# Re-spacing the SBUF placement of the split activation operands (h, mix, u), y and relu by small byte offsets

A Trainium2 kernel in raw Bass, reviewed for correctness before it was run.

## The reference

~~~python
import jax, jax.numpy as jnp
from jax import lax
import numpy as np
D_MODEL = 1024
BATCH = 1
SEQ = 512
DEPTH = 2
MLA_HEADS = 8
MLA_Q_LORA = 256
MLA_KV_LORA = 128
MLA_NOPE = 64
MLA_ROPE = 32
MLA_V = 64
SWA_HEADS = 8
SWA_KV_HEADS = 2
SWA_HEAD_DIM = 64
SWA_WINDOW = 128
SB_HEADS = 8
SB_HEAD_DIM = 64
D_FF = 4 * D_MODEL
BLOCK = 128
ROPE_THETA = 10000.0
EPS = 1e-6
N_BRANCHES = 3
MIX_A = MLA_HEADS * MLA_V
MIX_B = SWA_HEADS * SWA_HEAD_DIM
MIX_C = SB_HEADS * SB_HEAD_DIM
SPLIT_SIZES = (
    MLA_Q_LORA, MLA_KV_LORA, MLA_ROPE,
    SWA_HEADS * SWA_HEAD_DIM, SWA_KV_HEADS * SWA_HEAD_DIM, SWA_KV_HEADS * SWA_HEAD_DIM,
    SB_HEADS * SB_HEAD_DIM, SB_HEADS * SB_HEAD_DIM, SB_HEADS * SB_HEAD_DIM,
    N_BRANCHES * D_MODEL,
)
IN_WIDTH = sum(SPLIT_SIZES)
SPLIT_POINTS = [int(v) for v in np.cumsum(SPLIT_SIZES)[:-1]]
kernel_name = "hybrid_mla_swa_sinks_stickbreak_gated"
def rms_norm(x, g):
    xf = x.astype(jnp.float32)
    y = xf * lax.rsqrt(jnp.mean(xf * xf, axis=-1, keepdims=True) + EPS)
    return (y * g.astype(jnp.float32)).astype(x.dtype)
def rope(x, positions):
    d = x.shape[-1]
    inv = 1.0 / (ROPE_THETA ** (jnp.arange(0, d, 2, dtype=jnp.float32) / d))
    ang = positions.astype(jnp.float32)[..., None] * inv
    cos = jnp.cos(ang)[:, :, None, :]
    sin = jnp.sin(ang)[:, :, None, :]
    xf = x.astype(jnp.float32)
    x1, x2 = xf[..., : d // 2], xf[..., d // 2:]
    return jnp.concatenate([x1 * cos - x2 * sin, x2 * cos + x1 * sin], axis=-1).astype(x.dtype)
def to_blocks(t):
    b, s = t.shape[:2]
    return jnp.moveaxis(t.reshape(b, s // BLOCK, BLOCK, *t.shape[2:]), 1, 0)
def from_blocks(t):
    t = jnp.moveaxis(t, 0, 1)
    return t.reshape(t.shape[0], t.shape[1] * t.shape[2], *t.shape[3:])
def mla_branch(c_q, c_kv, k_rope, positions, g_q_lat, g_kv_lat, w_uq, w_ukv):
    B, S, _ = c_q.shape
    q = (rms_norm(c_q, g_q_lat) @ w_uq).reshape(B, S, MLA_HEADS, MLA_NOPE + MLA_ROPE)
    q_nope = q[..., :MLA_NOPE]
    q_pe = rope(q[..., MLA_NOPE:], positions)
    kv = (rms_norm(c_kv, g_kv_lat) @ w_ukv).reshape(B, S, MLA_HEADS, MLA_NOPE + MLA_V)
    k_nope, v = kv[..., :MLA_NOPE], kv[..., MLA_NOPE:]
    k_pe = rope(k_rope[:, :, None, :], positions)[:, :, 0]
    scale = (MLA_NOPE + MLA_ROPE) ** -0.5
    key_pos = jnp.arange(S)
    def block(args):
        qn, qp, i = args
        s = (jnp.einsum('bqhd,bkhd->bhqk', qn, k_nope, preferred_element_type=jnp.float32)
             + jnp.einsum('bqhd,bkd->bhqk', qp, k_pe, preferred_element_type=jnp.float32)) * scale
        q_pos = i * BLOCK + jnp.arange(BLOCK)
        s = jnp.where(key_pos[None, :] <= q_pos[:, None], s, -jnp.inf)
        p = jax.nn.softmax(s, axis=-1).astype(v.dtype)
        return jnp.einsum('bhqk,bkhd->bqhd', p, v)
    out = lax.map(block, (to_blocks(q_nope), to_blocks(q_pe), jnp.arange(S // BLOCK)))
    return from_blocks(out).reshape(B, S, MIX_A)
def swa_branch(q, k, v, positions, sinks):
    B, S, _ = q.shape
    G = SWA_HEADS // SWA_KV_HEADS
    n = S // BLOCK
    q = rope(q.reshape(B, S, SWA_HEADS, SWA_HEAD_DIM), positions)
    k = rope(k.reshape(B, S, SWA_KV_HEADS, SWA_HEAD_DIM), positions)
    v = v.reshape(B, S, SWA_KV_HEADS, SWA_HEAD_DIM)
    qb = q.reshape(B, n, BLOCK, SWA_KV_HEADS, G, SWA_HEAD_DIM)
    def band(t):
        tb = t.reshape(B, n, BLOCK, *t.shape[2:])
        prev = jnp.pad(tb, ((0, 0), (1, 0), (0, 0), (0, 0), (0, 0)))[:, :-1]
        return jnp.concatenate([prev, tb], axis=2)
    kb, vb = band(k), band(v)
    s = jnp.einsum('bnqkgd,bnskd->bnkgqs', qb, kb, preferred_element_type=jnp.float32) * SWA_HEAD_DIM ** -0.5
    qi = jnp.arange(BLOCK)[:, None] + BLOCK
    si = jnp.arange(2 * BLOCK)[None, :]
    diff = qi - si
    valid = (diff >= 0) & (diff < SWA_WINDOW)
    blk = jnp.arange(n)
    valid = valid[None] & ((blk[:, None, None] > 0) | (si[None] >= BLOCK))
    s = jnp.where(valid[None, :, None, None], s, -jnp.inf)
    sink = sinks.astype(jnp.float32).reshape(SWA_KV_HEADS, G)[None, None, :, :, None, None]
    m = jnp.maximum(jnp.max(s, axis=-1, keepdims=True), sink)
    p = jnp.exp(s - m)
    p = (p / (jnp.sum(p, axis=-1, keepdims=True) + jnp.exp(sink - m))).astype(v.dtype)
    o = jnp.einsum('bnkgqs,bnskd->bnqkgd', p, vb)
    return o.reshape(B, S, MIX_B)
def stick_breaking_branch(q, k, v):
    B, S, _ = q.shape
    q = q.reshape(B, S, SB_HEADS, SB_HEAD_DIM)
    k = k.reshape(B, S, SB_HEADS, SB_HEAD_DIM)
    v = v.reshape(B, S, SB_HEADS, SB_HEAD_DIM)
    scale = SB_HEAD_DIM ** -0.5
    key_pos = jnp.arange(S)
    def block(args):
        qb, i = args
        z = jnp.einsum('bqhd,bkhd->bhqk', qb, k, preferred_element_type=jnp.float32) * scale
        q_pos = i * BLOCK + jnp.arange(BLOCK)
        before = key_pos[None, :] < q_pos[:, None]
        log_1m_beta = jnp.where(before, jax.nn.log_sigmoid(-z), 0.0)
        tail = lax.cumsum(log_1m_beta, axis=3, reverse=True) - log_1m_beta
        a = jnp.where(before, jnp.exp(jax.nn.log_sigmoid(z) + tail), 0.0).astype(v.dtype)
        return jnp.einsum('bhqk,bkhd->bqhd', a, v)
    out = lax.map(block, (to_blocks(q), jnp.arange(S // BLOCK)))
    return from_blocks(out).reshape(B, S, MIX_C)
def hybrid_layer(x, positions, g_mix_pre, w_in, b_gate, g_q_lat, g_kv_lat, w_uq, w_ukv, swa_sinks,
                 w_o_mla, w_o_swa, w_o_sb, w_out, g_mix_post, g_mlp_pre, w_up, w_down, g_mlp_post):
    B, S, D = x.shape
    h = rms_norm(x, g_mix_pre)
    proj = h @ w_in
    (c_q, c_kv, k_rope, q_swa, k_swa, v_swa, q_sb, k_sb, v_sb, gate_logits) = jnp.split(proj, SPLIT_POINTS, axis=-1)
    o_a = mla_branch(c_q, c_kv, k_rope, positions, g_q_lat, g_kv_lat, w_uq, w_ukv) @ w_o_mla
    o_b = swa_branch(q_swa, k_swa, v_swa, positions, swa_sinks) @ w_o_swa
    o_c = stick_breaking_branch(q_sb, k_sb, v_sb) @ w_o_sb
    gates = jax.nn.sigmoid((gate_logits + b_gate).astype(jnp.float32)).astype(x.dtype)
    gates = gates.reshape(B, S, N_BRANCHES, D)
    mixed = gates[:, :, 0] * o_a + gates[:, :, 1] * o_b + gates[:, :, 2] * o_c
    x = x + rms_norm(mixed @ w_out, g_mix_post)
    h = rms_norm(x, g_mlp_pre)
    u = jnp.square(jax.nn.relu(h @ w_up))
    return x + rms_norm(u @ w_down, g_mlp_post)
def setup_inputs(seed: int = 0) -> dict:
    key = jax.random.key(seed)
    ks = jax.random.split(key, 24)
    f32 = jnp.float32
    def dense(k, fan_in, fan_out):
        return jax.random.normal(k, (DEPTH, fan_in, fan_out), f32) * fan_in ** -0.5
    def gain(k, n):
        return 1.0 + 0.05 * jax.random.normal(k, (DEPTH, n), f32)
    x = jax.random.normal(ks[0], (BATCH, SEQ, D_MODEL), f32)
    start = jax.random.randint(ks[1], (BATCH, 1), 0, 1024, dtype=jnp.int32)
    positions = start + jnp.arange(SEQ, dtype=jnp.int32)[None, :]
    return {
        "x": x,
        "positions": positions,
        "g_mix_pre": gain(ks[2], D_MODEL),
        "w_in": dense(ks[3], D_MODEL, IN_WIDTH),
        "b_gate": 0.02 * jax.random.normal(ks[4], (DEPTH, N_BRANCHES * D_MODEL), f32),
        "g_q_lat": gain(ks[5], MLA_Q_LORA),
        "g_kv_lat": gain(ks[6], MLA_KV_LORA),
        "w_uq": dense(ks[7], MLA_Q_LORA, MLA_HEADS * (MLA_NOPE + MLA_ROPE)),
        "w_ukv": dense(ks[8], MLA_KV_LORA, MLA_HEADS * (MLA_NOPE + MLA_V)),
        "swa_sinks": 0.5 * jax.random.normal(ks[9], (DEPTH, SWA_HEADS), f32),
        "w_o_mla": dense(ks[10], MIX_A, D_MODEL),
        "w_o_swa": dense(ks[11], MIX_B, D_MODEL),
        "w_o_sb": dense(ks[12], MIX_C, D_MODEL),
        "w_out": dense(ks[13], D_MODEL, D_MODEL),
        "g_mix_post": gain(ks[14], D_MODEL),
        "g_mlp_pre": gain(ks[15], D_MODEL),
        "w_up": dense(ks[16], D_MODEL, D_FF),
        "w_down": dense(ks[17], D_FF, D_MODEL),
        "g_mlp_post": gain(ks[18], D_MODEL),
    }
def reference(x, positions, g_mix_pre, w_in, b_gate, g_q_lat, g_kv_lat, w_uq, w_ukv, swa_sinks,
              w_o_mla, w_o_swa, w_o_sb, w_out, g_mix_post, g_mlp_pre, w_up, w_down, g_mlp_post):
    for l in range(DEPTH):
        x = hybrid_layer(x, positions, g_mix_pre[l], w_in[l], b_gate[l], g_q_lat[l], g_kv_lat[l],
                         w_uq[l], w_ukv[l], swa_sinks[l], w_o_mla[l], w_o_swa[l], w_o_sb[l], w_out[l],
                         g_mix_post[l], g_mlp_pre[l], w_up[l], w_down[l], g_mlp_post[l])
    return x
_drawn_inputs = setup_inputs
def setup_inputs(seed=0):
    import zlib
    import numpy as np
    out = dict(_drawn_inputs(seed))
    spreads = {}
    factors = {'b_gate': 7.508, 'g_q_lat': 5.988, 'g_kv_lat': 3.084, 'swa_sinks': 7.632}
    for name, (base, spread) in spreads.items():
        noise = np.random.default_rng([zlib.crc32(name.encode()), seed]).standard_normal(out[name].shape)
        drawn = base * np.exp(spread * noise) if base else spread * noise
        out[name] = __import__('jax').numpy.asarray(drawn.astype(out[name].dtype))
    for name, factor in factors.items():
        out[name] = (out[name] * factor).astype(out[name].dtype)
    return out
~~~

## The kernel before

This version passed the check below.

Parts that the change does not touch are left out, as marked.

~~~python
from contextlib import ExitStack
import concourse.bass as bass
import numpy as np
from concourse import mybir
ALU = mybir.AluOpType
ACT = mybir.ActivationFunctionType
F32 = mybir.dt.float32
F32R = mybir.dt.float32r
I32 = mybir.dt.int32
P = 128
DEPTH, D, SEQ = 2, 1024, 512
HEADS, HEAD = 8, 64
ROPE_DIM, Q_LORA, KV_LORA = 32, 256, 128
D_FF = 4096
WINDOW = 128
EPS = 1e-6
THETA = 10000.0
EPS_ROW = EPS * 1024 / 128
KT = D // P
NB = SEQ // P
PAIRS = HEADS // 2
CH = KT * P
GROUPS = D_FF // D
RING = 4
LINE = 64
ROW = SEQ * 4
HALF = 5
ALL, HALF_A, HALF_B = slice(0, SEQ), slice(0, SEQ // 2), slice(SEQ // 2, SEQ)
HALVES = (HALF_A, HALF_B)
def order():
    def mla(h, kinds):
        return [((kind, h), ("mla", h)) for kind in kinds]
    def own(*name):
        return [(name, name)]
    def turned(*name):
        return [(name, None)]
    def o(b, t):
        return [(("o", b, t), ("o", b, t // 2))]
    seq = [e for i in range(4) for e in own("latent", i)]
    seq += own("gate", 0, 0) + own("gate", 0, 1)
    for h in range(HEADS):
        seq += mla(h, ("mla_q", "mla_k") if h % 2 == 0 else ("mla_q",))
        if h == 0:
            seq += [(("mla_v", j), ("mla_v",)) for j in range(NB)]
        elif h + 1 < HEADS:
            seq += own("gate", 0, h + 1)
    seq += own("swa_k") + own("swa_vt") + own("swa_q", 0) + turned("swa_v") + own("swa_q", 1) + own("swa_q", 2)
    for t, name in enumerate((("swa_q", 3), ("stick", 0, 0), ("stick", 0, 1), ("stick_vt", 0))):
        seq += o(0, 2 * t) + o(0, 2 * t + 1) + own(*name)
    for p in range(PAIRS):
        more = p + 1 < PAIRS
        seq += own("stick", p + 1, 0) if more else own("gate", 2, 0)
        seq += turned("stick", 0, 2) if p == 0 else []
        seq += own("stick", p + 1, 1) if more else own("gate", 2, 1)
        seq += (own("stick_vt", p + 1) if more else own("gate", 2, 2)) + own("gate", 1, 2 * p)
        seq += (turned("stick", p + 1, 2) if more else own("gate", 2, 3)) + own("gate", 1, 2 * p + 1)
        seq += o(1, 2 * p) + o(1, 2 * p + 1)
    for t in range(0, KT, 2):
        seq += (own("gate", 2, t) + own("gate", 2, t + 1) if t > 3 else []) + o(2, t) + o(2, t + 1)
    def halved(*name):
        return [e for t in range(HALF) for e in own(*name, t)] \
            + [((*name, t, h), (*name, t)) for h in range(2) for t in range(HALF, KT)]
    seq += halved("out")
    seq += [e for t in range(KT) for e in own("up", 0, t)]
    for g in range(GROUPS):
        if g + 1 < GROUPS:
            seq += [e for t in range(KT) for e in own("up", g + 1, t)]
        seq += [e for t in range(KT) for e in own("down", g, t)] if g + 1 < GROUPS else halved("down", g)
    return seq
ORDER = order()
T = {tile: k for k, (tile, _) in enumerate(ORDER)}
TILES = len(T)
C = {}
for _, _chunk in ORDER:
    if _chunk and _chunk not in C:
        C[_chunk] = len(C)
CHUNKS = len(C)
LAST = [max(T[tile] for tile, chunk in ORDER if chunk and C[chunk] == c) for c in range(CHUNKS)]
SIDE_CHUNKS = [l * CHUNKS + C[name] for l in range(DEPTH) for name in (("latent", 0), ("latent", 1), ("up", 0, 0), ("up", 0, 1))
               if l or name[0] == "up"]
FETCHED = []
for gc in range(3, DEPTH * CHUNKS):
    if gc not in SIDE_CHUNKS:
        FETCHED.append(gc)
    if gc + KT // 2 in SIDE_CHUNKS:
        FETCHED.append(gc + KT // 2)
IN_RING = [gc for gc in range(DEPTH * CHUNKS) if gc not in SIDE_CHUNKS]
RING_AT = {gc: n for n, gc in enumerate(IN_RING)}
WIDTH = [4 * P if name == ("mla_v",) else (3 - name[1] % 2) * P if name[0] == "mla" else CH for name in C]
OUT_CHUNKS = [C["out", t] for t in range(KT)]
SIDE = [("latent", 2), ("up", 0, 2)]
LAST_HALF = [("out", KT - 1, 1), ("down", GROUPS - 1, KT - 1, 1)]
FIRST = [(0, 1), (1, 2), (2, 4), (4, 8)]
APART = [("mla_k", 0)] + [("mla_v", j) for j in range(NB - 1)]
G = {tile: k for k, tile in enumerate(tile for tile in T if tile not in SIDE + LAST_HALF + APART)}
V_PRE, V_GATE, V_Q, V_KV, V_POST, V_MPRE, V_MPOST, V_SINK = 0, 8, 32, 34, 35, 43, 51, 59
VECS = V_SINK + HEADS
IDENT, SWAP, NEG_TRI, NEG_ONE, ONE, MASK_CAUSAL, MASK_PREV, MASK_STRICT, NEG_PART, TRI01 = range(10)
N_CONST = 10 * P
TRIG = 4 * 4
PI_BELOW = 3.1415925
BIG = 1e30
TWO_PI = float(2 * np.pi)
def pi_parts():
    left, parts = 2 * np.pi, []
    for _ in range(3):
        e = 2.0 ** (7 - np.floor(np.log2(left)))
        part = np.floor(left * e) / e
        parts.append(float(part))
        left -= part
    return parts + [float(left)]
CAUSAL = [(0, 0, 512, 0, 0), (1, 128, 384, 1, 0), (3, 384, 128, 1, 384), (2, 256, 256, 2, 0)]
BANDED = [(0, 0, 256, 0, 0), (1, 128, 256, 0, 256), (2, 256, 256, 1, 0), (3, 384, 128, 1, 256)]
CAUSAL_COLS, BANDED_COLS = 1280, 896
POST, MPRE, MPOST = range(3)
SQUARES = 2 * KT - HALF
SQUARED_AT = (0, SQUARES, SQUARES + KT)
SUMMED_AT = (0, SQUARES - 2, SQUARES - 2 + KT - 1)
SUM_OF = {(POST, 0): 3, (POST, 1): 4, (MPRE, 0): 5, (MPOST, 0): 6, (MPOST, 1): 7}
SUMS_PRIOR = (0, 5, 6)
assert WINDOW == P, "a block sees itself and the one before it"
class Signal:
    def __init__(self, sem, per, now):
        self.sem, self.per, self.now = sem, per, now
    def __call__(self, n):
        return self.sem, self.per * self.now[0] + n
def trunk(nc, A_x, A_pos, A_w, A_vec, A_const, A_trig, A_first, out):
    x_spill = nc.dram_tensor("x_spill", (P, KT, SEQ), F32).ap()
    now = [0]
    with ExitStack() as ctx:
        at = [nc.sbuf_base + (-nc.sbuf_base) % LINE]
        def place(name, shape, dt, offset=None):
            size = int(np.prod(shape[1:])) * 4
            if offset is None:
                offset = at[0]
                at[0] += size + (-size) % LINE
            return nc.alloc_sbuf_tensor_at(name, shape, dt, offset=offset)
        def sem(name):
            return ctx.enter_context(nc.semaphore(name))
        tri01 = place("tri01", [P, P], F32)
        vec_all = place("vec_all", [P, DEPTH * VECS], F32)
        trig = place("trig", [P, TRIG], F32)
        b_less = place("b_less", [P, DEPTH * KT], F32)
        at[0] += -at[0] % ROW
        h_hi, h_lo = (place(n, [P, KT, SEQ], F32R) for n in ("h_hi", "h_lo"))
        ring = at[0]
        raw = place("raw", [P, RING, CH], F32)
        w_lo = place("w_lo", [P, RING, CH], F32R, ring)
        w_hi = place("w_hi", [P, RING, CH], F32R)
        tab = place("tab", [P, 4, SEQ], F32)
        cst = place("cst", [P, 9, P], F32R)
        rstd_x = place("rstd_x", [P, SEQ], F32)
        tmp = place("tmp", [P, SEQ], F32)
        def vec(i, rows=slice(0, P), layer=None):
            col = (now[0] if layer is None else layer) * VECS + i
            return vec_all[rows, col:col + 1]
        def less_b(i):
            col = now[0] * KT + i
            return b_less[:, col:col + 1]
        r1 = at[0]
        at[0] += 49152
        o_hi = [place("o_hi0", [P, PAIRS, SEQ], F32R, r1)]
        o_lo = [place("o_lo0", [P, PAIRS, SEQ], F32R, r1 + 8192)]
        side_raw = place("side_raw", [P, 2, CH], F32, r1 + 8192)
        side_lo = place("side_lo", [P, 2, CH], F32R, r1 + 8192)
        side_hi = place("side_hi", [P, 2, CH], F32R, r1 + 24576)
        mix = place("mix", [P, KT, SEQ], F32, r1 + 32768)
        u_hi = [place("u_hi0", [P, KT, SEQ], F32R, r1)]
        u_lo = [place("u_lo0", [P, KT, SEQ], F32R, r1 + 16384)]
        y = place("y", [P, KT, SEQ], F32, r1 + 32768)
        r2 = at[0]
        at[0] += 36864
        x_home = at[0]
        x = place("x", [P, KT, SEQ], F32)
        cqn_hi = place("cqn_hi", [P, 2, SEQ], F32R, r2)
        cqn_lo = place("cqn_lo", [P, 2, SEQ], F32R, r2 + 4096)
        ckn_hi = place("ckn_hi", [P, SEQ], F32R, r2 + 8192)
        ckn_lo = place("ckn_lo", [P, SEQ], F32R, r2 + 10240)
        mq_hi = place("mq_hi", [P, 2, SEQ], F32R, r2 + 12288)
        mq_lo = place("mq_lo", [P, 2, SEQ], F32R, r2 + 16384)
        mk_hi = place("mk_hi", [P, 2, SEQ], F32R, r2 + 20480)
        mk_lo = place("mk_lo", [P, 2, SEQ], F32R, r2 + 24576)
        mv_hi = place("mv_hi", [P, NB, PAIRS, 3, HEAD], F32R, r2 + 28672)
        mv_lo = place("mv_lo", [P, NB, PAIRS, 3, HEAD], F32R, r2 + 28672 + 12288)
        o_hi.append(place("o_hi1", [P, PAIRS, SEQ], F32R, x_home))
        o_lo.append(place("o_lo1", [P, PAIRS, SEQ], F32R, x_home + 8192))
        wq_hi = place("wq_hi", [P, PAIRS, SEQ], F32R, r2)
        wq_lo = place("wq_lo", [P, PAIRS, SEQ], F32R, r2 + 8192)
        wk_hi = place("wk_hi", [P, SEQ], F32R, r2 + 16384)
        wk_lo = place("wk_lo", [P, SEQ], F32R, r2 + 18432)
        wv_hi = place("wv_hi", [P, NB, 2, P], F32R, r2 + 20480)
        wv_lo = place("wv_lo", [P, NB, 2, P], F32R, r2 + 24576)
        sb_hi = [place(f"sb_hi{s}", [P, 2, SEQ], F32R, r2 + 12288 * s) for s in range(2)]
        sb_lo = [place(f"sb_lo{s}", [P, 2, SEQ], F32R, r2 + 12288 * s + 4096) for s in range(2)]
        sb_v = [place(f"sb_v{s}", [P, NB, 2, P], F32R, r2 + 12288 * s + 8192) for s in range(2)]
        sb0_hi = place("sb0_hi", [P, 2, SEQ], F32R, r2 + 28672)
        sb0_lo = place("sb0_lo", [P, 2, SEQ], F32R, r2 + 28672 + 4096)
        gate2 = place("gate2", [P, 4, SEQ], F32, r2)
        vt = [place("vt0", [P, SEQ], F32, r2 + 16384), place("vt1", [P, SEQ], F32, r2 + 34816)]
        sp_hi = place("sp_hi", [P, CAUSAL_COLS], F32R, r2 + 24576)
        sp_lo = place("sp_lo", [P, CAUSAL_COLS], F32R, r2 + 24576 + 5120)
        mix_hi = place("mix_hi", [P, KT, SEQ], F32R, r2)
        mix_lo = place("mix_lo", [P, KT, SEQ], F32R, r2 + 16384)
        u_hi.append(place("u_hi1", [P, KT, SEQ], F32R, r2))
        u_lo.append(place("u_lo1", [P, KT, SEQ], F32R, r2 + 16384))
        xsq = place("xsq", [P, KT, SEQ], F32, r2)
        csq = place("csq", [P, 3, SEQ], F32, r2 + 16384)
        rs02, rst2, rstd2 = (place(n, [P, 2, SEQ], F32, r1 + 4096 * i)
                             for i, n in enumerate(("rs02", "rst2", "rstd2")))
        cst_f = place("cst_f", [P, N_CONST], F32, r1)
        pos_i = place("pos_i", [P, SEQ], I32, r1 + 16384 + 14336)
        r3 = at[0]
        at[0] += 24576
        s_f = place("s_f", [P, CAUSAL_COLS], F32, r3)
        p_hi = place("p_hi", [P, CAUSAL_COLS], F32R, r3 + 5120)
        p_lo = place("p_lo", [P, CAUSAL_COLS], F32R, r3 + 10240)
        fb = [place("fb0", [P, CAUSAL_COLS], F32, r3), place("fb1", [P, CAUSAL_COLS], F32, r3 + 15360)]
        mx = place("mx", [P, SEQ], F32R, r3 + 15360)
        mxr = place("mxr", [P, SEQ], F32R, r3 + 17408)
        bs_f = [place(f"bs_f{s}", [P, BANDED_COLS], F32, r3 + 16896 * s) for s in range(2)]
        bp_hi = place("bp_hi", [P, BANDED_COLS], F32R, r3 + 3584)
        bp_lo = place("bp_lo", [P, BANDED_COLS], F32R, r3 + 7168)
        bmx = [place("bmx0", [P, SEQ], F32R, r1 + 16384 + 14336), place("bmx1", [P, SEQ], F32R, r3 + 10752)]
        bmxr = [place(f"bmxr{s}", [P, SEQ], F32R, r3 + 12800 + 2048 * s) for s in range(2)]
        of = place("of", [P, SEQ], F32, r3 + 20480)
        dn = place("dn", [P, SEQ], F32, r3 + 22528)
        sq = place("sq", [P, 2, SEQ], F32, r3)
        acc = place("acc", [P, SEQ], F32, r3 + 4096)
        rs0 = place("rs0", [P, SEQ], F32, r3 + 8192)
        rst = place("rst", [P, SEQ], F32, r3 + 10240)
        rstd = place("rstd", [P, SEQ], F32, r3 + 12288)
        rsq = place("rsq", [P, SEQ], F32, r3 + 14336)
        hf = place("hf", [P, 3, SEQ], F32, r3 + 16384)
        gate = place("gate", [P, 2, SEQ], F32, r3 + 20480)
        relu = place("relu", [P, 2, SEQ], F32, r2 + 32768)
        usq = place("usq", [P, 2, SEQ], F32, r3 + 18432)
        cf = place("cf", [P, 3, SEQ], F32, r1 + 16384)
        ra = place("ra", [P, SEQ], F32, r1 + 16384 + 6144)
        rb = place("rb", [P, SEQ], F32, r1 + 16384 + 8192)
        rp_hi = place("rp_hi", [P, SEQ], F32R, r1 + 16384 + 10240)
        rp_lo = place("rp_lo", [P, SEQ], F32R, r1 + 16384 + 12288)
        later_f = place("later_f", [P, 768], F32, r1 + 24576)
        later_hi = place("later_hi", [P, 640], F32R, r1 + 24576 + 3072)
        later_lo = place("later_lo", [P, 640], F32R, r1 + 24576 + 5632)
        tables = [place(f"tt{i}", [P, SEQ], F32, r1 + 16384 + (10240, 12288, 2048)[i]) for i in range(3)]
        cos_r, sin_r = cf[:, 1, :], cf[:, 2, :]
        COS, SIN, QPE = (tab[:, i, :] for i in range(3))
        mqf = place("mqf", [P, SEQ], F32, r1 + 16384 + 14336)
        bank = [ctx.enter_context(nc.psum_tensor(f"bank{i}", [P, SEQ], F32)) for i in range(8)]
        proj, score = bank[0:2], bank[2:5]
        pv_bank, rot_bank, norm_bank = bank[6], bank[7], bank[7]
        side_bank = bank[3]
        band = [[bank[2], bank[3]], [bank[4], bank[5]]]
        stick = [[(bank[2], 0), (bank[3], 0), (bank[4], 0)], [(bank[5], 0), (bank[7], 0), (bank[4], 256)]]
        STICK_COLS = (512, 512, 256)
        vec_loaded, angles_loaded, const_loaded = sem("vec_loaded"), sem("angles_loaded"), sem("const_loaded")
        x_loaded = [sem(f"x_loaded{t}") for t in range(KT)]
        first_loaded = [sem(f"first_loaded{i}") for i in range(len(FIRST))]
        first_hi, first_lo = sem("first_hi"), sem("first_lo")
        ones_set, warmed = sem("ones_set"), sem("array_warmed")
        const_set = sem("const_set")
        angle_set = sem("angle_set")
        stored = sem("stored")
        spilled = sem("x_spilled")
        setup_act, setup_dve = sem("setup_act"), sem("setup_dve")
        loaded = [sem(f"loaded{s}") for s in range(RING)]
        side_loaded = [sem(f"side_loaded{s}") for s in range(2)]
        free = [sem(f"tile_free{b}") for b in range(2)]
        def signal(name, per):
            return Signal(sem(name), per, now)
        whi = signal("w_hi_ready", CHUNKS)
        wlo = signal("w_lo_ready", CHUNKS)
        full = signal("tile_full", TILES)
        side_free = signal("side_free", 2)
        half_free = signal("last_half_free", 2)
        x_sq = signal("x_squared", 8)
        x_sum = signal("x_summed", 3)
        c_sq = signal("latent_squared", 3)
        c_sum = signal("latent_summed", 3)
        squared = signal("squared", 2 * SQUARES + KT)
        summed = signal("summed", 2 * (SQUARES - 2) + KT - 1)
        sum_all = signal("sum_all", 8)
        rs_guess = signal("rs_guess", 16)
        rs_square = signal("rs_square", 8)
        rs_step = signal("rs_step", 16)
        hf_set = signal("latent_scaled", 3)
        lat_h = signal("latent_hi_ready", 3)
        lat_l = signal("latent_lo_ready", 3)
        hhi = signal("h_hi_ready", 32)
        hlo = signal("h_lo_ready", 32)
        scaled_y = signal("scaled_y", 16)
        res = signal("residual", 16)
        rsq_set = signal("rsq_set", 1)
        y_rsq = signal("y_rsq", 8)
        kr_part = signal("kr_part", 1)
        kr_sum = signal("kr_sum", 1)
        kr_hi = signal("kr_hi", 2)
        kr_lo = signal("kr_lo", 2)
        mq_f = signal("mla_q_f", 8)
        mq_h = signal("mla_q_hi", 8)
        mq_l = signal("mla_q_lo", 8)
        mk_h = signal("mla_k_hi", 8)
        mk_l = signal("mla_k_lo", 4)
        mv_h = signal("mla_v_hi", 4)
        mv_l = signal("mla_v_lo", 4)
        mk_free = signal("first_key_out", 1)
        mv_ones = signal("mla_v_ones", 2)
        trig_r = signal("trig_scaled", 2)
        rp_h = signal("rope_in_hi", 5)
        rp_l = signal("rope_in_lo", 5)
        rot = signal("rotated", 5)
        rot_used = signal("rot_used", 5)
        rp_sum = signal("rope_sum", 5)
        rpo_h = signal("rope_out_hi", 5)
        rpo_l = signal("rope_out_lo", 5)
        wv_h = signal("swa_v_hi", 1)
        wv_ones = signal("swa_v_ones", 2)
        sbh = signal("sb_in_hi", 12)
        sbl = signal("sb_in_lo", 8)
        score_full = signal("score_full", 60)
        shared_half = signal("shared_half", 4)
        shift = signal("score_shifted", 40)
        mx_step = signal("max_step", 64)
        mx_all = signal("max_all", 16)
        p_exp = signal("p_exp", 40)
        p_h = signal("p_hi_ready", 24)
        p_l = signal("p_lo_ready", 24)
        pv_full = signal("pv_full", 24)
        pv_free = signal("pv_free", 24)
        sink_e = signal("sink_exp", 8)
        den = signal("denominator", 8)
        den_inv = signal("den_inv", 32)
        o_h = signal("o_hi_ready", 8)
        o_l = signal("o_lo_ready", 8)
        z_min = signal("z_min", 24)
        z_exp = signal("z_exp", 8)
        z_ln = signal("z_ln", 8)
        z_max = signal("z_max", 24)
        z_mask = signal("z_mask", 32)
        sp_h = signal("sp_hi_ready", 8)
        sp_l = signal("sp_lo_ready", 8)
        later_sum = signal("later_sum", 24)
        later_h = signal("later_hi_ready", 8)
        later_l = signal("later_lo_ready", 8)
        tail_full = signal("tail_full", 24)
        a_exp = signal("a_exp", 24)
        sbo_part = signal("sb_o_part", 8)
        sbo = signal("sb_o_set", 8)
        sbo_h = signal("sb_o_hi", 4)
        sbo_l = signal("sb_o_lo", 4)
        mix_add = signal("mix_add", 16)
        mix_gate = signal("mix_gate", 8)
        gate_set = signal("gate_set", 8)
        gate_c = signal("gate_c", 8)
        gate_step = signal("gate_step", 16)
        bias_less = sem("bias_negated")
        mix_h = signal("mix_hi_ready", 8)
        mix_l = signal("mix_lo_ready", 8)
        u_h = signal("u_hi_ready", 32)
        u_s = signal("u_squared", 32)
        u_l = signal("u_lo_ready", 32)
        def banks_of(n):
            return 3 * n if n < HEADS else 2 * n + HEADS
        def chunk_of(name):
            return C[name] if name in C else C[name[:-1]]
        def tiles_of(*name):
            return [(t, 0, (*name, t)) for t in range(HALF)] \
                + [(t, h, (*name, t, h)) for h in range(2) for t in range(HALF, KT)]
        def cols_of(t, h):
            return HALVES[h] if t >= HALF else ALL
        def square_of(j, t, h):
            return (t, ALL) if j == MPRE else (t + h * (KT - HALF), cols_of(t, h))
        def gathered(e):
            return 0 if e == 0 else e + 1 if e < KT - 1 else e
        def sum_bank(h):
            return pv_bank if h else norm_bank
        def slot(name):
            if name in SIDE:
                return 2, 2 * now[0] + SIDE.index(name)
            if name in LAST_HALF:
                return 3, 2 * now[0] + LAST_HALF.index(name)
            g = now[0] * len(G) + G[name]
            return g % 2, g // 2
        def tile_bank(name):
            return (proj + [side_bank, bank[4]])[slot(name)[0]]
        def k_bank(h):
            return tile_bank(("mla_k", h)) if h else bank[4]
        def k_freed(h):
            return freed(("mla_k", h)) if h else mk_free(1)
        def v_bank(j):
            return (bank[5], bank[7], pv_bank, tile_bank(("mla_v", NB - 1)))[j]
        def freed(name):
            b, n = slot(name)
            return (free + [side_free.sem, half_free.sem])[b], n + 1
        def free_of(name):
            return freed(name)[0]
        def chunk_at(c):
            return RING_AT[now[0] * CHUNKS + c] % RING
        def chunk_in(gc, ring_buffer, side_buffer):
            if gc in RING_AT:
                return ring_buffer[:, RING_AT[gc] % RING, :]
            return side_buffer[:, SIDE_CHUNKS.index(gc) % 2, :]
        def landed(gc):
            if gc in RING_AT:
                n = RING_AT[gc]
                return loaded[n % RING], 16 * (n // RING + (n % RING == 3))
            n = SIDE_CHUNKS.index(gc)
            return side_loaded[n % 2], 16 * (n // 2 + 1)
        def first(buffer, i):
            a, b = FIRST[i]
            return buffer[:, 0:3, :].rearrange("p s k -> p (s k)")[:, 3 * P * a:3 * P * b]
        def vt_at(p):
            return vt[1][:, :] if p else cf[:, 0, :]
        def gated_at(b, t):
            return gate2[:, t, :] if b == 2 and t < 4 else gate[:, t % 2, :]
        def stick_in_hi(p, i):
            return sb0_hi[:, i, :] if p == 0 and i < 2 else sb_hi[p % 2][:, i, :]
        def stick_in_lo(p, i):
            return sb0_lo[:, i, :] if p == 0 and i < 2 else sb_lo[p % 2][:, i, :]
        with nc.Block() as block:
            @block.sync
            def _(sp):
                sp.dma_start(vec_all[:, :], A_vec).then_inc(vec_loaded, 16)
                for t in range(KT):
                    sp.dma_start(x[:, t, :], A_x[:, t, :]).then_inc(x_loaded[t], 16)
                for gc in FETCHED:
                    c = gc % CHUNKS
                    if gc == RING:
                        sp.dma_start(cst_f[:, :], A_const).then_inc(const_loaded, 16)
                    if gc in SIDE_CHUNKS:
                        now[0] = gc // CHUNKS - (c < C["up", 0, 0])
                        sp.wait_ge(*full(T[("o", 2, KT - 1) if c >= C["up", 0, 0] else ("down", GROUPS - 2, KT - 1)] + 1))
                    elif gc >= RING:
                        gone = IN_RING[RING_AT[gc] - RING]
                        now[0] = gone // CHUNKS
# ... lines 436 to 453 left out
            def _(pe):
# ... lines 455 to 507 left out
                def three_halves(names, ready, j):
                    def piece(name, t, h):
                        cols = HALVES[h]
                        return three(tile_bank(name)[:, cols],
                                     [(weight(C[name], t), (h_hi[:, t, cols], h_lo[:, t, cols]))],
                                     start=t == 0 and h == 0, last=t == KT - 1)
                    for name in names:
# ... lines 515 to 528 left out
                def three_tiles(names):
                    for t in range(KT):
# ... lines 531 to 533 left out
                        for name in names:
                            mm = three(tile_bank(name)[:, :], [(weight(C[name], t), (h_hi[:, t, :], h_lo[:, t, :]))],
                                       start=t == 0, last=t == KT - 1)
                            if t == KT - 1:
# ... lines 538 to 714 left out
                def up(g):
                    if g == 0:
                        three_halves([("up", 0, t) for t in range(3)], 2 * KT, POST)
                    for t in range(0 if g else 3, KT):
                        if g == 1 and t == 3:
                            norm_sum(MPRE)
                        tile(("up", g, t), h_hi, h_lo)
                def down(g):
                    if g + 1 == GROUPS:
                        halved(("down", g), u_hi[g % 2], u_lo[g % 2], MPOST, (u_l, KT * g))
                        return
                    for t in range(KT):
                        tile(("down", g, t), u_hi[g % 2], u_lo[g % 2], (u_l, KT * g) if t == 0 else None)
                pe.wait_ge(ones_set, 1)
                keep_warm(13)
                pe.matmul(bank[2][:, :], cst[:, ONE, :], cst[:, 0:4, :], start=True, stop=True,
                          skip_group_check=True).then_inc(warmed, 1)
                for now[0] in range(DEPTH):
                    if now[0]:
                        three_halves([("latent", i) for i in range(3)], 0, MPOST)
                    else:
                        three_tiles([("latent", i) for i in range(3)])
                    tile(("latent", 3), h_hi, h_lo, None, x_square_sum)
                    pe.wait_ge(*c_sum(2))
                    column_sums(bank[5], [csq[:, 0, :]]).then_inc(sum_all.sem, 1)
                    pe.wait_ge(*c_sum(3))
                    column_sums(pv_bank, [csq[:, 2, :]]).then_inc(sum_all.sem, 1)
                    tile(("gate", 0, 0), h_hi, h_lo)
                    tile(("gate", 0, 1), h_hi, h_lo)
                    mla_q(0)
                    for j in range(NB - 1):
# ... lines 746 to 748 left out
                    mla_q(1)
                    tile(("gate", 0, 2), h_hi, h_lo, None, lambda: mla_shift(0))
                    for h in range(HEADS):
                        if h + 1 < HEADS:
# ... lines 753 to 755 left out
                        if h == HEADS - 1:
                            tile(("swa_q", 0), h_hi, h_lo)
                        mla_values(h)
                        between = (lambda: mla_shift(h + 1)) if h + 1 < HEADS else None
                        if h + 3 < HEADS:
                            tile(("gate", 0, h + 3), h_hi, h_lo, None, between)
                        elif h == HEADS - 3:
                            tile(("swa_k",), h_hi, h_lo, None, between)
                        elif h == HEADS - 2:
                            tile(("swa_vt",), h_hi, h_lo, None, between)
                            rotate(0)
                    turn(("swa_v",), ("swa_vt",), vt_at(None))
                    rotate(1)
                    tile(("swa_q", 1), h_hi, h_lo)
                    band_scores(0)
                    rotate(2)
                    tile(("swa_q", 2), h_hi, h_lo)
                    pe.wait_ge(*freed(("swa_v",)))
                    pe.wait_ge(*wv_ones(2))
                    pe.wait_ge(*o_l(PAIRS))
                    for t in range(PAIRS):
# ... lines 777 to 785 left out
                        if t + 1 < PAIRS:
                            tile((("swa_q", 3), ("stick", 0, 0), ("stick", 0, 1))[t], h_hi, h_lo)
                        band_values(n)
                        if t + 1 < PAIRS:
                            band_scores(t + 1)
                    stick_scores(0)
                    band_values(HEADS - 1)
                    tile(("stick_vt", 0), h_hi, h_lo)
                    for p in range(PAIRS):
                        more = p + 1 < PAIRS
                        if more:
                            tile(("stick", p + 1, 0), h_hi, h_lo)
                            if p == 0:
                                turn(("stick", 0, 2), ("stick_vt", 0), vt_at(0))
                            tile(("stick", p + 1, 1), h_hi, h_lo)
                        else:
                            tile(("gate", 2, 0), h_hi, h_lo)
                            tile(("gate", 2, 1), h_hi, h_lo)
                        stick_tail(2 * p)
                        if more:
                            tile(("stick_vt", p + 1), h_hi, h_lo)
                        else:
                            tile(("gate", 2, 2), h_hi, h_lo)
                        stick_tail(2 * p + 1)
                        stick_values(2 * p)
                        tile(("gate", 1, 2 * p), h_hi, h_lo)
                        if more:
                            turn(("stick", p + 1, 2), ("stick_vt", p + 1), vt_at(p + 1))
                        else:
                            tile(("gate", 2, 3), h_hi, h_lo)
                        tile(("gate", 1, 2 * p + 1), h_hi, h_lo)
                        if more:
                            stick_scores(p + 1)
# ... lines 819 to 826 left out
                    for t in range(0, KT, 2):
                        if t > 3:
                            tile(("gate", 2, t), h_hi, h_lo)
                            tile(("gate", 2, t + 1), h_hi, h_lo)
                        if t == 0:
                            pe.wait_ge(*sbo_l(PAIRS))
                        out_tile(2, t)
                        out_tile(2, t + 1)
                    halved(("out",), mix_hi, mix_lo, POST, (mix_l, 0))
                    up(0)
                    for g in range(GROUPS):
# ... lines 838 to 843 left out
            def _(act):
                LN_EXP = "natural_log_exp_and_others"
# ... lines 846 to 880 left out
                def next_in(t, gain, cols=ALL):
                    act.activation(h_hi[:, t, cols], x[:, t, cols], ACT.Copy, scale=gain)\
                       .then_inc(hhi.sem, 2 if cols is ALL else 1)
                def x_square(t):
# ... lines 885 to 1009 left out
                def mix_high(t):
                    act.wait_ge(*mix_add(KT + t + 1))
                    act.activation(mix_hi[:, t, :], mix[:, t, :], ACT.Copy).then_inc(mix_h.sem, 1)
                def up(g):
                    for t in range(KT):
# ... lines 1015 to 1019 left out
                        if g < GROUPS - 1:
                            tile_ready(name)
                            if n > 1:
                                act.wait_ge(*u_s(n - 1))
                                act.wait_ge(*u_h(n - 1))
                            act.activation(relu[:, n % 2, :], tile_bank(name)[:, :], ACT.Relu).then_inc(free_of(name), 1)
                        act.wait_ge(*freed(name))
                        act.activation(u_hi[g % 2][:, t, :], relu[:, n % 2, :], ACT.Square).then_inc(u_h.sem, 1)
                        if g == 0:
                            square(MPRE, t, x[:, t, :])
# ... lines 1030 to 1307 left out
            def _(dve):
# ... lines 1309 to 1370 left out
                def next_lo(t, n, gain, cols=ALL):
                    dve.wait_ge(*hhi(n))
                    dve.scalar_tensor_tensor(out=h_lo[:, t, cols], in0=x[:, t, cols], scalar=gain,
                                             in1=h_hi[:, t, cols].bitcast(F32), op0=ALU.mult,
                                             op1=ALU.subtract).then_inc(hlo.sem, 2 if cols is ALL else 1)
                def residual(p, h, n0, then):
# ... lines 1377 to 1593 left out
                def mix_low(t):
                    dve.wait_ge(*mix_h(t + 1))
                    dve.tensor_tensor(mix_lo[:, t, :], mix[:, t, :], mix_hi[:, t, :].bitcast(F32), ALU.subtract)\
                       .then_inc(mix_l.sem, 1)
                def up(g):
                    for t in range(KT):
# ... lines 1600 to 1605 left out
                        if g == GROUPS - 1:
                            tile_ready(name)
                            dve.wait_ge(*u_s(n - 1))
                            dve.wait_ge(*u_h(n - 1))
                            dve.scalar_tensor_tensor(out=relu[:, n % 2, :], in0=tile_bank(name)[:, :], scalar=0.0,
                                                     in1=rstd[:, :], op0=ALU.max, op1=ALU.mult).then_inc(free_of(name), 1)
                        dve.wait_ge(*freed(name))
                        if n > 1:
                            dve.wait_ge(*u_l(n - 1))
                        dve.tensor_tensor(usq[:, n % 2, :], relu[:, n % 2, :], relu[:, n % 2, :], ALU.mult)\
                           .then_inc(u_s.sem, 1)
                        dve.wait_ge(*u_h(n + 1))
                        dve.wait_ge(*u_s(n + 1))
                        dve.tensor_tensor(u_lo[g % 2][:, t, :], usq[:, n % 2, :], u_hi[g % 2][:, t, :].bitcast(F32),
                                          ALU.subtract).then_inc(u_l.sem, 1)
                        if g == 0:
# ... lines 1622 to 2072 left out
def kernel(**inputs):
# ... lines 2074 to 2082 left out
    for l in range(DEPTH):
        for n in ("g_mix_pre", "b_gate", "g_q_lat", "g_kv_lat", "g_mix_post", "g_mlp_pre", "g_mlp_post"):
            vecs.append(a[n][l].reshape(-1, P).T)
        vecs.append(_np.broadcast_to(a["swa_sinks"][l][None, :], (P, HEADS)))
    const, trig = constants()
    arrays = {
# ... lines 2089 to 2095 left out
    args = [nc.dram_tensor(f"in_{n}", v.shape, _mybir.dt.from_np(v.dtype), kind="ExternalInput").ap()
            for n, v in arrays.items()]
    out = nc.dram_tensor("out_y", (P, KT, SEQ), F32, kind="ExternalOutput").ap()
# ... lines 2099 to 2103 left out
~~~

## The change

The change staggers the start addresses of the large hi/lo operand buffers, so that `h_hi`/`h_lo`, `u_hi`/`u_lo` and `mix_hi`/`mix_lo` no longer begin on the same multiple of a 2 KiB row. Regions h, r1 and r2 grow by 512, 256 and 384 bytes to hold the offsets. `y` and `relu` move up behind the buffers that grew toward them. Instructions, semaphores and arithmetic stay as they were.

~~~diff
--- before.py
+++ after.py
@@ -141,9 +141,12 @@
         vec_all = place("vec_all", [P, DEPTH * VECS], F32)
         trig = place("trig", [P, TRIG], F32)
         b_less = place("b_less", [P, DEPTH * KT], F32)
         at[0] += -at[0] % ROW
-        h_hi, h_lo = (place(n, [P, KT, SEQ], F32R) for n in ("h_hi", "h_lo"))
+        h = at[0]
+        h_hi = place("h_hi", [P, KT, SEQ], F32R, h + 64)
+        h_lo = place("h_lo", [P, KT, SEQ], F32R, h + 16384 + 128)
+        at[0] += 2 * 16384 + 512
         ring = at[0]
         raw = place("raw", [P, RING, CH], F32)
         w_lo = place("w_lo", [P, RING, CH], F32R, ring)
         w_hi = place("w_hi", [P, RING, CH], F32R)
@@ -157,20 +160,20 @@
         def less_b(i):
             col = now[0] * KT + i
             return b_less[:, col:col + 1]
         r1 = at[0]
-        at[0] += 49152
+        at[0] += 49152 + 256
         o_hi = [place("o_hi0", [P, PAIRS, SEQ], F32R, r1)]
         o_lo = [place("o_lo0", [P, PAIRS, SEQ], F32R, r1 + 8192)]
         side_raw = place("side_raw", [P, 2, CH], F32, r1 + 8192)
         side_lo = place("side_lo", [P, 2, CH], F32R, r1 + 8192)
         side_hi = place("side_hi", [P, 2, CH], F32R, r1 + 24576)
         mix = place("mix", [P, KT, SEQ], F32, r1 + 32768)
-        u_hi = [place("u_hi0", [P, KT, SEQ], F32R, r1)]
-        u_lo = [place("u_lo0", [P, KT, SEQ], F32R, r1 + 16384)]
-        y = place("y", [P, KT, SEQ], F32, r1 + 32768)
+        u_hi = [place("u_hi0", [P, KT, SEQ], F32R, r1 + 32)]
+        u_lo = [place("u_lo0", [P, KT, SEQ], F32R, r1 + 16384 + 256)]
+        y = place("y", [P, KT, SEQ], F32, r1 + 32768 + 256)
         r2 = at[0]
-        at[0] += 36864
+        at[0] += 36864 + 384
         x_home = at[0]
         x = place("x", [P, KT, SEQ], F32)
         cqn_hi = place("cqn_hi", [P, 2, SEQ], F32R, r2)
         cqn_lo = place("cqn_lo", [P, 2, SEQ], F32R, r2 + 4096)
@@ -198,12 +201,12 @@
         gate2 = place("gate2", [P, 4, SEQ], F32, r2)
         vt = [place("vt0", [P, SEQ], F32, r2 + 16384), place("vt1", [P, SEQ], F32, r2 + 34816)]
         sp_hi = place("sp_hi", [P, CAUSAL_COLS], F32R, r2 + 24576)
         sp_lo = place("sp_lo", [P, CAUSAL_COLS], F32R, r2 + 24576 + 5120)
-        mix_hi = place("mix_hi", [P, KT, SEQ], F32R, r2)
-        mix_lo = place("mix_lo", [P, KT, SEQ], F32R, r2 + 16384)
-        u_hi.append(place("u_hi1", [P, KT, SEQ], F32R, r2))
-        u_lo.append(place("u_lo1", [P, KT, SEQ], F32R, r2 + 16384))
+        mix_hi = place("mix_hi", [P, KT, SEQ], F32R, r2 + 96)
+        mix_lo = place("mix_lo", [P, KT, SEQ], F32R, r2 + 16384 + 384)
+        u_hi.append(place("u_hi1", [P, KT, SEQ], F32R, r2 + 96))
+        u_lo.append(place("u_lo1", [P, KT, SEQ], F32R, r2 + 16384 + 384))
         xsq = place("xsq", [P, KT, SEQ], F32, r2)
         csq = place("csq", [P, 3, SEQ], F32, r2 + 16384)
         rs02, rst2, rstd2 = (place(n, [P, 2, SEQ], F32, r1 + 4096 * i)
                              for i, n in enumerate(("rs02", "rst2", "rstd2")))
@@ -231,9 +234,9 @@
         rstd = place("rstd", [P, SEQ], F32, r3 + 12288)
         rsq = place("rsq", [P, SEQ], F32, r3 + 14336)
         hf = place("hf", [P, 3, SEQ], F32, r3 + 16384)
         gate = place("gate", [P, 2, SEQ], F32, r3 + 20480)
-        relu = place("relu", [P, 2, SEQ], F32, r2 + 32768)
+        relu = place("relu", [P, 2, SEQ], F32, r2 + 32768 + 384)
         usq = place("usq", [P, 2, SEQ], F32, r3 + 18432)
         cf = place("cf", [P, 3, SEQ], F32, r1 + 16384)
         ra = place("ra", [P, SEQ], F32, r1 + 16384 + 6144)
         rb = place("rb", [P, SEQ], F32, r1 + 16384 + 8192)
~~~

## The check

The check is the build for the chip, then a run in the instruction-level simulator with its race detector on. The run must end, and the outputs must be finite and agree with the reference within bounds. The ways it can end:

A. it passes
B. a data race: two accesses to the same memory (SBUF, PSUM or DRAM) that nothing orders, a PSUM bank conflict among them
C. a semaphore race: a wait that different increments can meet, or an increment or clear that is not ordered with a wait and can change what the wait sees
D. deadlock or hang: instructions wait on each other for ever, whether the build finds the cycle, the simulator stops, or the run times out
E. NaN or inf turns up in an output or on the way
F. wrong values: finite, but they differ from the reference by more than the check allows
G. a read of memory that was never written or still holds another tile's data, or an access out of bounds
H. the build refuses the kernel: no space, an operand or instruction that the hardware rules do not allow, or a check of the builder such as low-precision accumulation
I. the chip stops the program with an error

## The review, before the run

No instruction or wait changes, so semaphore counts, PSUM banks and matmul flags are those of the passing version. The risk is aliasing. r1 and r2 hold many overlaid buffers, and some of the old overlays matched row for row. A shift that is not a whole 2048-byte row makes a row touch two rows of whatever lies under it.

**Space.** The regions sum to 209408 bytes after the alignment to `ROW`. The growth is 512 + 256 + 384 = 1152. With a 2 KiB prefix and about 208 KiB usable, the end is 212608 of 212992. All offsets are multiples of 4, as float32r needs. Safe, if tight.

**h.** `h_hi` is h+64..16448, `h_lo` is h+16512..32896, and the ring starts at h+33280. Disjoint.

**r1.**
- `u_hi0` is 32..16416, `u_lo0` is 16640..33024, and `y` is 33024..49408, the new end of r1. These are disjoint.
- `u_lo0[3]` (22784..24832) now enters slot 0 of `side_hi` (24576), and `u_hi0[3]` enters slot 0 of `side_lo` by 32 bytes. Those weights serve `("up", 0, 0)`. Row 3 is written only after `("up", 0, 3)` is full, which PE issues later. Safe.
- Side loads for layer 1 wait for `("down", GROUPS - 2, KT - 1)`, after PE's last read of the u0 buffers. Safe.
- `y[t]` now straddles `mix[t]` and `mix[t+1]`. An `out` tile contracts over all eight rows, so its completion implies every `mix_l`. All reads of `mix` are over. Safe.
- `mix` in layer 1 over the old `y`: the latents need the whole residual first. Safe.

**r2 tail.** `mix_lo`/`u_lo1` are 16768..33152, `relu` is 33152..37248, and x begins at 37248. Disjoint. `o_hi1` and `o_lo1` move with x. They overlap `mv_*`, whose PE reads precede `band_values` in program order. `xsq` and `csq` over u1 come after the last `down`. Safe on the visible code.

**r2 head: `mix_hi` against `gate2`.** This place deserves the least trust. `gate2` stays at r2, four rows of 2048 bytes. It holds the third branch's gates: `gated_at` returns `gate2[:, t, :] if b == 2 and t < 4`. Before, `mix_hi[t]` covered exactly `gate2[t]`. The guard in `mix_high` fits that layout exactly: `act.wait_ge(*mix_add(KT + t + 1))` says that step t of branch 2 has consumed its gate.

Now `mix_hi` starts at r2+96:
- `mix_hi[0]` is 96..2144, and `gate2[1]` is 2048..4096. They share 96 bytes, which is 24 columns on all partitions.
- `mix_hi[1]` is 2144..4192, which enters `gate2[2]` at 4096.
- `mix_hi[2]` is 4192..6240, which enters `gate2[3]` at 6144.

ACT writes `mix_hi[0]` once `mix_add` reaches KT+1. Step 1 of branch 2 still has to read `gate2[1]` for its product with o(2,1), and it signals only at KT+2. Nothing visible makes ACT wait for KT+2. In the other direction, the gate step has no reason to wait for `mix_h` unless `mix_low(t)` precedes step t+1.

If VectorE runs step t+1 before `mix_low(t)`, as is natural to hide ACT's latency, ACT's write and VectorE's read are unordered and the detector reports them. If `mix_low(t)` comes first, `dve.wait_ge(*mix_h(t + 1))` orders the two the wrong way round. The gate's first 24 columns are then already overwritten, and the values are wrong. It passes only if the hidden code reads every later gate before the `mix_add` that releases ACT, for example products running one step ahead into another buffer.

**Numerics and initialisation.** Unchanged apart from that overlap. The gaps between buffers are never read.

Chances: A 7%, B 77%, C 1%, D 1%, E 1%, F 10%, G 1%, H 2%, I 0%.

Forecast: B

## The result

The version read memory that it had not written, or went out of bounds.

~~~text
RuntimeError: Attempt to read data for sbuf tensor gate2_98 (id: 55) accessed memory that's potentially conflicting with
  - mix_hi_103 (line 137, 
~~~

## The repair

A later version passed the same check. Against the failing version:

~~~diff
--- before.py
+++ after.py
@@ -192,19 +192,19 @@
         wk_hi = place("wk_hi", [P, SEQ], F32R, r2 + 16384)
         wk_lo = place("wk_lo", [P, SEQ], F32R, r2 + 18432)
         wv_hi = place("wv_hi", [P, NB, 2, P], F32R, r2 + 20480)
         wv_lo = place("wv_lo", [P, NB, 2, P], F32R, r2 + 24576)
         sb_hi = [place(f"sb_hi{s}", [P, 2, SEQ], F32R, r2 + 12288 * s) for s in range(2)]
         sb_lo = [place(f"sb_lo{s}", [P, 2, SEQ], F32R, r2 + 12288 * s + 4096) for s in range(2)]
         sb_v = [place(f"sb_v{s}", [P, NB, 2, P], F32R, r2 + 12288 * s + 8192) for s in range(2)]
         sb0_hi = place("sb0_hi", [P, 2, SEQ], F32R, r2 + 28672)
         sb0_lo = place("sb0_lo", [P, 2, SEQ], F32R, r2 + 28672 + 4096)
-        gate2 = place("gate2", [P, 4, SEQ], F32, r2)
+        gate2 = place("gate2", [P, 4, SEQ], F32, r2 + 96)
         vt = [place("vt0", [P, SEQ], F32, r2 + 16384), place("vt1", [P, SEQ], F32, r2 + 34816)]
         sp_hi = place("sp_hi", [P, CAUSAL_COLS], F32R, r2 + 24576)
         sp_lo = place("sp_lo", [P, CAUSAL_COLS], F32R, r2 + 24576 + 5120)
         mix_hi = place("mix_hi", [P, KT, SEQ], F32R, r2 + 96)
         mix_lo = place("mix_lo", [P, KT, SEQ], F32R, r2 + 16384 + 384)
         u_hi.append(place("u_hi1", [P, KT, SEQ], F32R, r2 + 96))
         u_lo.append(place("u_lo1", [P, KT, SEQ], F32R, r2 + 16384 + 384))
         xsq = place("xsq", [P, KT, SEQ], F32, r2)
         csq = place("csq", [P, 3, SEQ], F32, r2 + 16384)
~~~

## Why

The fault is one changed placement beside one unchanged placement. `mix_hi = place("mix_hi", [P, KT, SEQ], F32R, r2 + 96)` moved by 96 bytes, while `gate2 = place("gate2", [P, 4, SEQ], F32, r2)` stayed.

Both buffers have rows of SEQ × 4 = 2048 bytes and share r2 on purpose. `gated_at` keeps the third branch's gates for t < 4 in `gate2[:, t, :]`, and `mix_hi[t]` is later written over the gate that step t has consumed.

Before the change both began at r2, so `mix_hi[t]` covered exactly `gate2[t]`. The visible guard in `mix_high` fits that layout: `act.wait_ge(*mix_add(KT + t + 1))`. It says that step t of the last branch is done and says nothing of step t+1.

After the change, relative to r2:
- `mix_hi[0]` is 96..2144 and `gate2[1]` is 2048..4096, so they share 2048..2144.
- `mix_hi[1]` is 2144..4192 and takes 4096..4192 from `gate2[2]`.
- `mix_hi[2]` is 4192..6240 and takes 6144..6240 from `gate2[3]`.

Each overlap is 96 bytes, or 24 fp32 columns on all partitions.

The likely course of events is this. Step t signals `mix_add`, ScalarE writes `mix_hi[t]`, and the first 24 columns of gate t+1 now hold `mix_hi` data. The later read through `gate2` meets bytes that were last written through another tensor. The simulator refuses it: "Attempt to read data for sbuf tensor gate2_98 (id: 55) accessed memory that's potentially conflicting with", followed by `mix_hi_103`.

The passing earlier version shows that an overlap of two tensors is not refused in itself, since the two buffers overlapped there as well. What is new between these two is the overlap of `mix_hi[t]` with `gate2[t+1]` for t < 3.

The repair changes one line: `gate2` moves to `r2 + 96`. Then `gate2[t]` and `mix_hi[t]` again cover the same bytes, from 96 + 2048t to 2144 + 2048t, and the existing wait protects each gate until it is used. By the visible code this cures the fault and does not merely silence the check.

`gate2` now ends at 8288 and enters `sb_v[0]` at 8192 by 96 bytes. The repaired version passed, so that new overlap does no harm under the check.

The new offsets of `h_hi`, `h_lo`, the u buffers, `y`, `mix_lo` and `relu` are all still in the repaired version. They are therefore not enough to cause this failure, and the printed part of the message names none of them.

The evidence leaves three things open. The message is cut off and does not name the row or the reading instruction. The code of the step that multiplies by the gate is left out, so the engine that reads is not shown. It is also open whether a wait orders the write of `mix_hi[t]` before the read of `gate2[t+1]`, or whether the two were unordered and the write came first in the simulator.

## On a chip

By the code, a chip would very likely be harmed too: ScalarE's write replaces the first 24 columns of a gate that is still needed, and the branch is then scaled by finite but wrong numbers without any error. If no wait orders the write and the read, the damage would depend on timing, because the Trainium skill's "Trainium Architecture — The Big Picture" says that the engines run in parallel and synchronise only through semaphores. It was not run on a chip.

## The review in hindsight

The review named the cause and chose the wrong letter. It singled out `mix_hi` against `gate2` as the place that deserves the least trust, computed the 96 shared bytes of the first row pair, and gave where the other two pairs overlap. It also saw that `act.wait_ge(*mix_add(KT + t + 1))` fits the old layout exactly and that nothing visible makes ScalarE wait for step t+1.

The step that went wrong was from fault to symptom. For the unordered case it wrote "the detector reports them". For the ordered case it wrote "The gate's first 24 columns are then already overwritten, and the values are wrong".

In both cases it overlooked that the simulator tracks which tensor's data a byte holds. `gate2` and `mix_hi` are separate `place` calls, hence separate tensors over the same bytes. Once a `mix_hi` write lands first, a read through `gate2` is refused on the spot, before any value can be compared. G was given 1% although the ordered case leads straight to it.

## What to carry to other kernels

When a buffer that overlays another is moved by less than a row, recompute which rows of every overlaid tensor each of its rows now touches. A wait that frees row t says nothing of later rows, so check that the new row t touches no row that the wait does not free. Where both partners of such an overlay are shifted together, as the repair does here, check again what other buffers each of them now touches. In this simulator a read through one tensor of bytes that another tensor has since overwritten can be reported as a bad read rather than as a race or as wrong values.
